# A change to a kernel

A Trainium2 kernel in Tile. Each change is traced through the code before it is run; then its result is given, and at the end why.

## The inputs

From the reference program:

~~~python
D_MODEL = 1024
BATCH = 1
SEQ = 256
DEPTH = 2
DEC_BATCH = 8
DEC_SEQ = 4
PAST_LEN = 1024
PAGE_SIZE = 128
N_META = 16
HEAD_DIM = 64
N_Q_HEADS = 8
N_KV_HEADS = 2
Q_PER_KV = N_Q_HEADS // N_KV_HEADS
ATTN_WIDTH = N_Q_HEADS * HEAD_DIM
KV_WIDTH = N_KV_HEADS * HEAD_DIM
WINDOW = 128
ATTN_BLOCK = 128
ROPE_THETA = 10000.0
D_RNN = D_MODEL
N_LRU_BLOCKS = 8
LRU_BLOCK = D_RNN // N_LRU_BLOCKS
CONV_W = 4
LRU_C = 8.0
D_FF = -(-8 * D_MODEL // (3 * 256)) * 256
LN_EPS = 1e-5
NEG_INF = -1e30
DEEPNORM_ALPHA = (2 * DEPTH) ** 0.25
DEEPNORM_BETA = (8 * DEPTH) ** -0.25
Q_END = ATTN_WIDTH
K_END = Q_END + KV_WIDTH
V_END = K_END + KV_WIDTH
XR_END = V_END + D_RNN
GATE_END = XR_END + D_RNN
GA_END = GATE_END + D_MODEL
D_IN = GA_END + D_MODEL
kernel_name = 'griffin_swa_sink_rglru_deepnorm_meta_step'
~~~

The reference program's inputs, by name, type and shape:

~~~text
x_prompt: float32 [1, 256, 1024]
x_sample: float32 [8, 4, 1024]
cache_win_k: float32 [2, 8, 128, 2, 64]
cache_win_v: float32 [2, 8, 128, 2, 64]
state_conv: float32 [2, 8, 3, 1024]
state_lru: float32 [2, 8, 1024]
meta_tokens: float32 [16, 1024]
w_in: float32 [2, 1024, 4864]
w_attn_proj: float32 [2, 512, 1024]
w_lru_proj: float32 [2, 1024, 1024]
w_out: float32 [2, 1024, 1024]
attn_sinks: float32 [2, 8]
conv_w: float32 [2, 4, 1024]
conv_b: float32 [2, 1024]
lru_wa: float32 [2, 8, 128, 128]
lru_ba: float32 [2, 1024]
lru_wx: float32 [2, 8, 128, 128]
lru_bx: float32 [2, 1024]
lru_lambda: float32 [2, 1024]
ln1_g: float32 [2, 1024]
ln1_b: float32 [2, 1024]
w_ffn_in: float32 [2, 1024, 5632]
w_ffn_out: float32 [2, 2816, 1024]
ln2_g: float32 [2, 1024]
ln2_b: float32 [2, 1024]
~~~

## The kernel

This version passes the check below.

~~~python
import functools
import itertools
import math
from contextlib import ExitStack
import concourse.bass as bass
import concourse.tile as tile
from concourse import mybir
F32 = mybir.dt.float32
F32R = mybir.dt.float32r
BF = mybir.dt.bfloat16
AF = mybir.ActivationFunctionType
OP = mybir.AluOpType
AX = mybir.AxisListType
D = 1024
T = 304
NMETA = 16
SEQ = 256
NP = NMETA + SEQ
NB = 8
NS = 4
WIN = 128
DFF = 2816
DEPTH = 2
ALPHA = (2 * DEPTH) ** 0.25
EPS = 1e-5
EXT = 3 + NP + 7 * NB
CW = EXT - 3
SAMP0 = NP + 3
NVEC = 12
CW0, CB, BA, BX, LAM, G1, B1, G2, B2 = 0, 4, 5, 6, 7, 8, 9, 10, 11
BIG = -8e30
PLAN = (
    dict(a0=10, ad=2, c0=14, cd=1, g0=18, gd=0.75, r=23.5, p0=29.5, pd=1, m0=33.5, sx=21.5, vt=8),
    dict(a0=12, ad=3.5, c0=13.5, cd=1.5, g0=16.5, gd=1.25, r=26, p0=26, pd=2.25, m0=30, sx=9, vt=8),
)
LRU_AT = {("ga", 3): 0, ("ga", 5): 1, ("ga", 7): 2, ("gate", 1): 3}
GROUP = (("k", 0), ("v", 0), ("q", 0), ("q", 1))
NWARM = 8
NC = 2
HOOK = 4
BEHIND = ((0, 3, 4, 5), (0, 4, 7, 9))
FINISH = ((), (), (), range(8), (), ())
PIECES = (0, 1, 2)
LO_POOL = frozenset()
ON_POOL = {("conv", 1), ("fo", 1), ("gb", 0), ("gg", 0), ("gg", 1), ("gh", 0), ("gh", 1), ("gh4", 0), ("radd", 1), ("sq", 1), ("sum", 0), ("sum", 1), ("x0", 0)}
TAIL = (0, 2, 3, 5, 4, 1, 6, 7)
POOL_OFF = (1, 3, 4, 6, 7)
POOL_MUL = (3, 4, 6, 7)
DVE_AFF = (1, 2, 4, 5, 7)
RAW, WB, SLOTS = 3, 5, 51
FPARTS = ((0, 8), (8, 14), (14, 22))
LAG = 1
NGA = (2, 2)
def ffn_order():
    order, due = [], {min(b + LAG, 22): (a, b) for a, b in FPARTS}
    for f in range(2, 23):
        if f in due:
            order.append(due[f])
        if f < 22:
            order.append(f)
    return order
def unit_list():
    units = []
    for l in range(DEPTH):
        def w_in(col):
            return [("w_in", l, k, col) for k in range(8)]
        for p in range(4):
            units.append(("m", [("w_in", l, k, c) for k in (2 * p, 2 * p + 1) for c in GROUP]))
        for t in (2, 3):
            units.append(("m", w_in(("q", t))))
        for t in range(NGA[l]):
            units.append(("m", w_in(("ga", t))))
        for t in range(8):
            units.append(("m", w_in(("xr", t))))
        for c in ("ga", "gate", "gl"):
            for t in range(NGA[l] if c == "ga" else 0, 8):
                units.append(("m", w_in((c, t))))
                j = LRU_AT.get((c, t))
                if j is not None:
                    units.append(("l", [("lru", l, 2 * j + i, w) for i in range(2) for w in range(2)]))
        for t in range(0, 8, 2):
            units.append(("m", [("ap", l, k, t + i) for i in range(2) for k in range(4)]))
        for t in range(8):
            units.append(("m", [("rp", l, k, t) for k in range(8)]))
        for t in range(8):
            units.append(("m", [("out", l, k, t) for k in range(8)]))
        for p in range(4):
            units.append(("m", [("fi", l, k, h * 22 + f) for k in (2 * p, 2 * p + 1) for f in (0, 1) for h in (0, 1)]))
        for f in ffn_order():
            if isinstance(f, tuple):
                units += [("m", [("fo", l, k, t) for k in range(*f)]) for t in range(8)]
            else:
                units += [("m", [("fi", l, k, h * 22 + f) for k in range(8)]) for h in range(2)]
    return units
def chunk_list(units):
    chunks, u = [], 0
    while u < len(units):
        c, n = [], 0
        while u < len(units) and n + len(units[u][1]) <= 16:
            n += len(units[u][1])
            c.append(u)
            u += 1
        chunks.append(c)
    return chunks
UNITS = unit_list()
CHUNKS = chunk_list(UNITS)
def trunk_kernel(ctx, tc, I, O):
    nc = tc.nc
    dve, act, pe, pool, sp = nc.vector, nc.scalar, nc.tensor, nc.gpsimd, nc.sync
    consts = ctx.enter_context(tc.tile_pool(name="consts", bufs=1))
    wpool = ctx.enter_context(tc.tile_pool(name="wpool", bufs=1))
    slots = ctx.enter_context(tc.tile_pool(name="slots", bufs=1))
    small = ctx.enter_context(tc.tile_pool(name="small", bufs=1))
    psum = ctx.enter_context(tc.tile_pool(name="psum", bufs=1, space=bass.MemoryType.PSUM))
    LA = WB - 1
    def slot(name, shape, dt=F32):
        n = 1
        for s in shape[1:]:
            n *= s
        assert n <= 2 * EXT, (name, shape)
        t = slots.tile([128, 2 * EXT], dt, name=name, tag="s", bufs=SLOTS)
        v = t[:, :n]
        if len(shape) == 3:
            v = v.rearrange("p (a b) -> p a b", a=shape[1])
        elif len(shape) == 4:
            v = v.rearrange("p (a b c) -> p a b c", a=shape[1], b=shape[2])
        return v
    def bank(name="ps"):
        return psum.tile([128, 512], F32, name=name, tag="p", bufs=8)
    def tiny(tag, n, dt=F32, bufs=4):
        return small.tile([128, n], dt, name=nm(tag), tag=tag, bufs=bufs)
    def on(key, l):
        return pool if (key, l) in ON_POOL else dve
    uid = [0]
    def nm(s):
        uid[0] += 1
        return f"{s}_{uid[0]}"
    offs, o = [], 0
    for c in CHUNKS:
        offs.append(o)
        o += 128 * 128 * sum(len(UNITS[u][1]) for u in c)
    chunk_of = {u: i for i, c in enumerate(CHUNKS) for u in c}
    raw, parts = {}, {}
    state = {"chunk": 0, "unit": 0}
    def load_chunk():
        i = state["chunk"]
        if i >= len(CHUNKS):
            return
        state["chunk"] += 1
        n = 128 * sum(len(UNITS[u][1]) for u in CHUNKS[i])
        t = wpool.tile([128, 2048], F32, name=f"raw{i}", tag="raw", bufs=RAW)
        src = bass.AP(tensor=I["wts"].tensor, offset=I["wts"].offset + offs[i], ap=[[n, 128], [1, n]])
        if i == 0:
            for a, b in ((0, 512), (512, 1024), (1024, n)):
                sp.dma_start(t[:, a:b], src[:, a:b])
                if a == 0:
                    for h in range(2):
                        sp.dma_start(xt[0][:, h], I["xT"][0][:, h])
                elif a == 512:
                    sp.dma_start(xt[1], I["xT"][1])
        elif i == 1:
            for a, b in ((0, 1024), (1024, n)):
                sp.dma_start(t[:, a:b], src[:, a:b])
        else:
            sp.dma_start(t[:, :n], src)
        raw[i] = t
    def prep(between=()):
        u = state["unit"]
        state["unit"] += 1
        kind, tiles = UNITS[u]
        i = chunk_of[u]
        o = 128 * sum(len(UNITS[x][1]) for x in CHUNKS[i] if x < u)
        n = 128 * len(tiles)
        if kind == "l":
            hi = slot(nm("lwh"), [128, n], F32R)
            lo = slot(nm("lwl"), [128, n], F32R)
        else:
            hi = wpool.tile([128, 1024], F32R, name=nm("wh"), tag="wh", bufs=WB)
            lo = wpool.tile([128, 1024], F32R, name=nm("wl"), tag="wl", bufs=WB)
        pieces = 2 if u in PIECES else 1
        for p in range(pieces):
            s = slice(p * n // pieces, (p + 1) * n // pieces)
            r = raw[i][:, o + s.start:o + s.stop]
            act.activation(hi[:, s], r, AF.Copy)
            (pool if u in LO_POOL else dve).tensor_sub(lo[:, s], r, hi[:, s].bitcast(F32))
            for f in between[p:p + 1]:
                f()
        parts[u] = (hi, lo)
        if u == CHUNKS[i][-1]:
            del raw[i]
            load_chunk()
    main_units = [u for u, x in enumerate(UNITS) if x[0] == "m"]
    order = {u: j for j, u in enumerate(main_units)}
    def ahead(u):
        j = min(order[u] + LA, len(main_units) - 1)
        while state["unit"] <= main_units[j]:
            prep()
    warm = slot("warm", [128, 512], BF)
    dve.memset(warm, 0.0)
    wps = bank("warmps")
    for _ in range(NWARM):
        pe.matmul(wps, warm[:, :128], warm, start=True, stop=True)
    xt = []
    for j in range(4):
        t = slot(f"xt{j}", [128, 2, T])
        xt.append(t)
    load_chunk()
    sp.dma_start(xt[2], I["xT"][2])
    load_chunk()
    sp.dma_start(xt[3], I["xT"][3])
    def const(name, shape, dt=F32, eng=None):
        t = consts.tile(shape, dt, name=name)
        (eng or sp).dma_start(t, I[name])
        return t
    load_chunk()
    identf = const("identf", [128, 128])
    identb = const("identb", [128, 128], BF)
    cvec = const("cvec", [128, DEPTH, NVEC, 8])
    sinks = const("sinks", [128, DEPTH, 9])
    mask1 = const("mask1", [128, 144], BF)
    mask2 = const("mask2", [128, 256], BF)
    mask0 = const("mask0", [16, 16], BF)
    masks = const("masks", [128, 2, 160], BF)
    stc = const("stc", [128, DEPTH, 8, NB, 3])
    sth = const("sth", [128, DEPTH, 8, NB])
    cache = {}
    def load_cache(l):
        for n, w in (("kc", WIN + NS), ("vc", 128)):
            for j in range(2):
                cache[n, j] = slot(nm(n), [128, 4, w])
        for j in range(2):
            sp.dma_start(cache["kc", j][:, :, :WIN], I["kcache"][l][:, 4 * j:4 * j + 4])
            sp.dma_start(cache["vc", j], I["vcache"][l][:, 4 * j:4 * j + 4])
    def load_rope():
        t = slot(nm("rope"), [128, 2, T])
        sp.dma_start(t, I["rope"])
        return t[:, 0, :], t[:, 1, :]
    ones = consts.tile([128, 128], F32, name="ones")
    dve.memset(ones, 1.0 / D)
    onesm = consts.tile([128, 128], F32, name="onesm")
    dve.memset(onesm, -1.0 / D)
    onesc = consts.tile([128, 128], F32, name="onesc")
    dve.memset(onesc, 1.0 / (128 * NC))
    eps = consts.tile([128, 1], F32, name="eps")
    dve.memset(eps, EPS)
    qblk = consts.tile([128, NB, 2, 4, NS], F32, name="qblk")
    dve.memset(qblk, 0.0)
    def vec(l, v, i):
        return cvec[:, l, v, i:i + 1]
    nsink = consts.tile([128, DEPTH, 9], F32, name="nsink")
    hb = consts.tile([128, DEPTH, 2, 8], F32, name="hb")
    sps = consts.tile([128, DEPTH, 8], F32, name="sps")
    ag = consts.tile([128, DEPTH, 4, 8], F32, name="ag")
    bch = consts.tile([128, DEPTH, 2, 8, 2], F32R, name="bch")
    bcl = consts.tile([128, DEPTH, 2, 8, 2], F32R, name="bcl")
    def derive():
        pool.tensor_scalar(nsink, sinks, -1.0, None, op0=OP.mult)
        pool.tensor_scalar(hb, cvec[:, :, BA:BX + 1, :], 0.5, None, op0=OP.mult)
        pool.tensor_scalar(ag, cvec[:, :, G1:B2 + 1, :], ALPHA, None, op0=OP.mult)
        for i, v in enumerate((B1, B2)):
            for j, w in enumerate((v, v - 1)):
                pool.tensor_copy(bch[:, :, i, :, j], cvec[:, :, w, :])
                pool.tensor_sub(bcl[:, :, i, :, j], cvec[:, :, w, :], bch[:, :, i, :, j].bitcast(F32))
        lam = cvec[:, :, LAM, :]
        w = consts.tile([128, 6, DEPTH, 8], F32, name="spw")
        e, z, z2, p, mx, sp_ = (w[:, i] for i in range(6))
        act.activation(e, lam, AF.Abs)
        act.activation(e, e, AF.Exp, scale=-1.0)
        pool.tensor_scalar(z, e, 2.0, None, op0=OP.add)
        dve.reciprocal(z, z)
        pool.tensor_mul(z, z, e)
        pool.tensor_mul(z2, z, z)
        pool.memset(p, 1.0 / 19)
        for n in range(17, 0, -2):
            pool.tensor_mul(p, p, z2)
            pool.tensor_scalar(p, p, 1.0 / n, None, op0=OP.add)
        pool.tensor_mul(p, p, z)
        pool.tensor_scalar(mx, lam, -1.0, 0.0, op0=OP.mult, op1=OP.max)
        pool.tensor_scalar(p, p, 2.0, None, op0=OP.mult)
        pool.tensor_add(sp_, p, mx)
        pool.tensor_scalar(sps, sp_, 2.0, None, op0=OP.mult)
    class Split:
        def __init__(self, name, width):
            self.name, self.width, self.pairs = name, width, {}
        def pair(self, j):
            if j not in self.pairs:
                self.pairs[j] = tuple(slot(nm(self.name + c), [128, 2, self.width], F32R) for c in "hl")
            return self.pairs[j]
        def at(self, k, cs):
            h, lo = self.pair(k // 2)
            return h[:, k % 2, cs], lo[:, k % 2, cs]
    class State:
        pass
    def split(parts, x, scale=None):
        h, lo = parts
        if scale is None:
            act.activation(h, x, AF.Copy)
            dve.tensor_sub(lo, x, h.bitcast(F32))
        else:
            act.activation(h, x, AF.Copy, scale=scale)
            dve.scalar_tensor_tensor(lo, x, scale, h.bitcast(F32), op0=OP.mult, op1=OP.subtract)
    def product(ps, n, u, i0, ks, xs, cs, start=True, stop=True):
        hi, lo = parts[u]
        for i, k in enumerate(ks):
            w = slice((i0 + i) * 128, (i0 + i + 1) * 128)
            xh, xl = xs.at(k, cs)
            first, last = start and i == 0, stop and i == len(ks) - 1
            pe.matmul(ps[:, :n], hi[:, w], xh, start=first, stop=False)
            pe.matmul(ps[:, :n], lo[:, w], xh, start=False, stop=False)
            pe.matmul(ps[:, :n], hi[:, w], xl, start=False, stop=last)
    X = []
    xs = Split("x", T)
    with tc.manual_schedule(engines={mybir.EngineType.Activation, mybir.EngineType.DVE}):
        def split_x(t):
            split(xs.at(t, slice(0, T)), xt[t // 2][:, t % 2, :])
        prep((lambda: split_x(0), lambda: split_x(1)))
        for t in range(2, 8):
            if t % 2 == 0:
                prep()
            split_x(t)
    def first_x():
        for j in range(4):
            x = slot(nm("X"), [128, 2, T])
            on("x0", 0).tensor_scalar(x, xt[j], ALPHA, None, op0=OP.mult)
            X.append(x)
        derive()
    un = iter(main_units)
    def job(name, n, src, cs, ks=range(8), fills=()):
        u = next(un)
        ahead(u)
        ps = bank(nm(name))
        ks, h = list(ks), (len(ks) + 1) // 2
        product(ps, n, u, 0, ks[:h], src, cs, stop=False)
        for f, a in fills:
            f(*a)
        product(ps, n, u, h, ks[h:], src, cs, start=False)
        return ps
    def grouped(name, cols, src, between=None):
        bs = [bank(nm(name)) for _ in cols]
        for p in range(4):
            u = next(un)
            ahead(u)
            hi, lo = parts[u]
            for i in range(2):
                k = 2 * p + i
                if k == HOOK and between is not None:
                    between()
                w = [slice((4 * i + c) * 128, (4 * i + c + 1) * 128) for c in range(4)]
                for c, (ccs, n) in enumerate(cols):
                    xh, xl = src.at(k, ccs)
                    pe.matmul(bs[c][:, :n], hi[:, w[c]], xh, start=k == 0, stop=False)
                    pe.matmul(bs[c][:, :n], lo[:, w[c]], xh, start=False, stop=False)
                for c, (ccs, n) in enumerate(cols):
                    xh, xl = src.at(k, ccs)
                    pe.matmul(bs[c][:, :n], hi[:, w[c]], xl, start=False, stop=k == 7)
        return bs
    before = R = off = fold = None
    for l in range(DEPTH):
        c0 = 0 if l == 0 else NMETA
        W = T - c0
        cs = slice(c0, T)
        allc = slice(0, T)
        last_layer = l == DEPTH - 1
        qr = [slot(nm("qr"), [128, 2, T]) for _ in range(2)]
        kr = slot(nm("kr"), [128, T])
        vt = slot(nm("vt"), [128, T])
        vz = slot(nm("vz"), [128, 2, 2, 128])
        v0 = slot(nm("v0"), [128, 2, 128])
        pool.memset(vz, 0.0)
        pool.memset(v0[:, 0], 0.0)
        cos, sin = load_rope()
        load_cache(l)
        def unfold(ps, n, ccs, out=None):
            if fold is None:
                return ps[:, :n]
            t = slot(nm("un"), [128, n])
            c2 = tiny("c2", 2)
            dve.tensor_copy(c2, ps[:, n:n + 2])
            dve.scalar_tensor_tensor(t, off[:, ccs], c2[:, 1:], ps[:, :n], op0=OP.mult, op1=OP.add)
            dve.tensor_mul(t, t, R[:, ccs])
            out = t if out is None else out
            act.activation(out, t, AF.Identity, bias=c2[:, :1])
            return out
        def rope(ps, out, ccs, n):
            ps = unfold(ps, n, ccs)
            sw = slot(nm("sw"), [128, T])
            for a, b in ((0, 32), (32, 0), (64, 96), (96, 64)):
                act.activation(sw[a:a + 32, :n], ps[b:b + 32, :n], AF.Copy)
            dve.tensor_mul(out, ps[:, :n], cos[:, ccs])
            on("sin", l).tensor_mul(sw[:, :n], sw[:, :n], sin[:, ccs])
            on("radd", l).tensor_add(out, out, sw[:, :n])
        def evac_k(ps):
            rope(ps, kr, allc, T)
            pool.dma_start(O["wkp"][l], kr[:, 144:272])
            for j in range(2):
                k = cache["kc", j]
                act.activation(k[:, :, WIN:], kr[:, NP + 16 * j:NP + 16 * j + 16].rearrange("p (b s) -> p b s", b=4), AF.Copy)
                pool.dma_start(O["wks"][l][:, 4 * j:4 * j + 4], k[:, :, NS:])
        def evac_v(ps):
            if fold is None:
                act.activation(vt, ps[:, :T], AF.Copy)
            else:
                unfold(ps, T, allc, vt)
        def v_turn():
            p = bank(nm("vT"))
            p3 = p.rearrange("p (a b) -> p a b", a=4)
            for j, (a, b) in enumerate(((0, 16), (16, 144), (144, 272), (272, 304))):
                pe.transpose(p3[:b - a, j, :], vt[:, a:b], identf)
            for g in range(2):
                d = slice(64 * g, 64 * g + 64)
                act.activation(vz[:, :, g, d], p3[:, 1:3, d], AF.Copy)
                act.activation(v0[32 * g:32 * g + 16, 0, d], p3[:16, 0, d], AF.Copy)
                pool.dma_start(O["wvp"][l][:, d], vz[:, 1, g, d])
            act.activation(v0[:32, 1, :], p3[:32, 3, :], AF.Copy)
            pool.dma_start(O["wvn"][l], v0[:32, 1, :])
            for j in range(2):
                pool.dma_start(O["wvs"][l][:, 4 * j:4 * j + 4], cache["vc", j][NS:])
        attn = Split("at", T)
        VN = v0[:, 1, :]
        BLK = {
            0: dict(q0=0, nq=16, keys=(0, 16), mask=mask0, first=True, v=()),
            1: dict(q0=16, nq=128, keys=(0, 144), mask=mask1, first=True, v=(0,)),
            2: dict(q0=144, nq=128, keys=(16, 272), mask=mask2, first=False, v=(0, 1)),
        }
        class Unit:
            stages = ("scores", "turn", "values")
            def __init__(self, b, ts):
                self.B, self.ts, self.nt = BLK[b], ts, len(ts)
            def scores(self):
                B, nt = self.B, self.nt
                nq, (k0, k1) = B["nq"], B["keys"]
                nk = k1 - k0
                p3 = [bank(nm("sc"))[:nq, :].rearrange("p (a b) -> p a b", a=nt)[:, :, :nk] for _ in range(2)]
                for p in p3:
                    pe.matmul(p, identb[:nq, :nq], B["mask"][:nq, None, :].to_broadcast([nq, nt, nk]),
                              start=True, stop=False, skip_group_check=True)
                for a, t in enumerate(self.ts):
                    for g in range(2):
                        gs = slice(64 * g, 64 * g + 64)
                        pe.matmul(p3[g][:, a, :], qr[t // 2][gs, t % 2, B["q0"]:B["q0"] + nq], kr[gs, k0:k1],
                                  start=False, stop=True, skip_group_check=True)
                w = tiny("aw", 40).rearrange("p (n g t) -> p n g t", n=5, g=2)[:nq, :, :, :nt]
                mx, neg, rs, es, rec = (w[:, n] for n in range(5))
                sk = nsink[:nq, l, :8].rearrange("p (g t) -> p g t", g=2)[:, :, self.ts[0]:self.ts[0] + nt]
                for g in range(2):
                    dve.tensor_reduce(mx[:, g], p3[g], axis=AX.X, op=OP.max)
                dve.scalar_tensor_tensor(neg, mx, -0.125, sk, op0=OP.mult, op1=OP.min)
                dve.tensor_sub(es, neg, sk)
                act.activation(es, es, AF.Exp)
                self.P = [slot(nm("P"), [128, nt, nk]) for _ in range(2)]
                for g in range(2):
                    for a in range(nt):
                        act.activation(self.P[g][:nq, a, :], p3[g][:, a, :], AF.Exp, bias=neg[:, g, a:a + 1],
                                       scale=0.125, accum_out=rs[:, g, a:a + 1])
                dve.tensor_add(es, es, rs)
                dve.reciprocal(rec, es)
                for g in range(2):
                    P = self.P[g][:nq]
                    dve.tensor_mul(P, P, rec[:, g, :, None].to_broadcast([nq, nt, nk]))
            def turn(self):
                B, nt = self.B, self.nt
                nq, nf, nv = B["nq"], 16 * B["first"], len(B["v"])
                n = nt * nq
                if nf:
                    self.F = slot(nm("PF"), [128, n])
                    pool.memset(self.F[:48], 0.0)
                self.PT = []
                for g in range(2):
                    p = bank(nm("pt"))
                    for j in range(nv):
                        for a in range(nt):
                            pe.transpose(p[:, j * n + a * nq:j * n + (a + 1) * nq],
                                         self.P[g][:nq, a, nf + 128 * j:nf + 128 * (j + 1)], identf[:nq, :nq])
                    if nf:
                        for a in range(nt):
                            pe.transpose(p[:16, nv * n + a * nq:nv * n + (a + 1) * nq], self.P[g][:nq, a, :16],
                                         identf[:nq, :nq])
                        act.activation(self.F[32 * g:32 * g + 16], p[:16, nv * n:(nv + 1) * n], AF.Copy)
                    if nv:
                        x = slot(nm("PT"), [128, nv, n])
                        act.activation(x, p[:, :nv * n].rearrange("p (a b) -> p a b", a=nv), AF.Copy)
                        self.PT.append(x)
            def values(self):
                B, nt = self.B, self.nt
                nq, q0 = B["nq"], B["q0"]
                o = bank(nm("o"))[:, :nt * nq]
                todo = [(vz[:, v, g, :], self.PT[g][:, j]) for j, v in enumerate(B["v"]) for g in range(2)]
                if B["first"]:
                    todo.append((v0[:48, 0, :], self.F[:48]))
                for i, (v, x) in enumerate(todo):
                    pe.matmul(o, v, x, start=i == 0, stop=i == len(todo) - 1)
                o = o.rearrange("p (a b) -> p a b", a=nt)
                for i in range(0, nt, 2):
                    split([x[:, :, q0:q0 + nq] for x in attn.pair(self.ts[i] // 2)], o[:, i:i + 2])
        class Sample:
            stages = ("scores", "turn", "values", "back")
            def scores(self):
                for g in range(2):
                    gs = slice(64 * g, 64 * g + 64)
                    for j in range(2):
                        act.activation(qblk[gs, :, g, 2 * j:2 * j + 2, :].rearrange("p b t s -> p t b s"),
                                       qr[j][gs, :, NP:].rearrange("p t (b s) -> p t b s", b=NB), AF.Copy)
                qf = qblk.rearrange("p b g t s -> p (b g t s)")
                ps = bank(nm("ss"))
                p3 = ps[:, :320].rearrange("p (a b) -> p a b", a=2)
                pe.matmul(p3, identb, masks, start=True, stop=False, skip_group_check=True)
                for h in range(2):
                    pe.matmul(p3[:, h, 128:], qf[:, h * 128:(h + 1) * 128], kr[:, NP:],
                              start=False, stop=True, skip_group_check=True)
                for b in range(NB):
                    r = slice(32 * (b % 4), 32 * (b % 4) + 32)
                    pe.matmul(p3[r, b // 4, :128], qf[:, b * 32:(b + 1) * 32], cache["kc", b // 4][:, b % 4, :WIN],
                              start=False, stop=True, skip_group_check=True)
                w = tiny("sw", 8)
                self.w = w
                dve.tensor_reduce(w[:, 0:2], p3, axis=AX.X, op=OP.max)
                dve.tensor_scalar(w[:, 2:4], w[:, 0:2], -0.125, nsink[:, l, 8:9], op0=OP.mult, op1=OP.min)
                self.P = slot(nm("sP"), [128, 2, 160])
                for h in range(2):
                    act.activation(self.P[:, h, :], p3[:, h, :], AF.Exp, bias=w[:, 2 + h:3 + h], scale=0.125,
                                   accum_out=w[:, 4 + h:5 + h])
                dve.tensor_scalar(w[:, 6:8], w[:, 2:4], sinks[:, l, 8:9], None, op0=OP.add)
                act.activation(w[:, 6:8], w[:, 6:8], AF.Exp)
            def turn(self):
                w = self.w
                dve.tensor_add(w[:, 4:6], w[:, 4:6], w[:, 6:8])
                dve.reciprocal(w[:, 4:6], w[:, 4:6])
                p = bank(nm("spt"))
                p3 = p.rearrange("p (a b) -> p a b", a=4)
                self.PT = slot(nm("sPT"), [128, 4, 128])
                for h in range(2):
                    pe.transpose(p3[:, h, :], self.P[:, h, :128], identf)
                    pe.transpose(p3[:32, 2 + h, :], self.P[:, h, 128:], identf)
                act.activation(self.PT[:, :2], p3[:, :2], AF.Copy)
                act.activation(self.PT[:32, 2:], p3[:32, 2:], AF.Copy)
            def values(self):
                p = bank(nm("so"))
                p3 = p[:, :256].rearrange("p (a b) -> p a b", a=2)
                for h in range(2):
                    pe.matmul(p3[:, h, :], self.PT[:32, 2 + h, :], VN[:32, :],
                              start=h == 0, stop=False, skip_group_check=True)
                for b in range(NB):
                    r = slice(32 * (b % 4), 32 * (b % 4) + 32)
                    pe.matmul(p3[r, b // 4, :], self.PT[:, b // 4, r], cache["vc", b // 4][:, b % 4, :],
                              start=False, stop=True, skip_group_check=True)
                self.O = slot(nm("sO"), [128, 2, 128])
                dve.tensor_mul(self.O, p3, self.w[:, 4:6, None].to_broadcast([128, 2, 128]))
            def back(self):
                p = bank(nm("sot"))
                for h in range(2):
                    pe.transpose(p[:, h * 128:(h + 1) * 128], self.O[:, h, :], identf)
                for g in range(2):
                    gs = slice(64 * g, 64 * g + 64)
                    for j in range(2):
                        src = p[gs, :256].rearrange("p (b g t s) -> p g t b s", b=NB, g=2, t=4)[:, g, 2 * j:2 * j + 2]
                        split([x[gs, :, NP:].rearrange("p t (b s) -> p t b s", b=NB) for x in attn.pair(j)], src)
        au = [Unit(1, (0, 1)), Unit(1, (2, 3)), Unit(2, (0, 1)), Unit(2, (2, 3))]
        if l == 0:
            au.insert(0, Unit(0, (0, 1, 2, 3)))
        au.insert(2, Sample())
        ext, xc, ta, tb, tv, gel = {}, {}, {}, {}, {}, {}
        xcs, rec = Split("xc", CW), Split("rec", T)
        cso = small.tile([128, 8, 27], F32, name=nm("cso"), tag="cso", bufs=1)
        hso = small.tile([128, 8, 9], F32, name=nm("hso"), tag="hso", bufs=1)
        lru_u = {l: [u for u in range(len(UNITS)) if UNITS[u][0] == "l" and UNITS[u][1][0][1] == l]}
        last_act = [None]
        def evac_xr(ps, t):
            j, i = divmod(t, 2)
            if i == 0:
                ext[j] = slot(nm("ext"), [128, 2, EXT])
                pool.memset(ext[j][:, :, 0:3], 0.0)
                pool.tensor_copy(ext[j][:, :, SAMP0:].rearrange("p a (b s) -> p a b s", b=NB)[:, :, :, 0:3],
                                 stc[:, l, 2 * j:2 * j + 2])
            e = ext[j][:, i]
            act.activation(e[:, 3:SAMP0], ps[:, :NP], AF.Copy)
            act.activation(e[:, SAMP0:].rearrange("p (b s) -> p b s", b=NB)[:, :, 3:],
                           ps[:, NP:T].rearrange("p (b s) -> p b s", b=NB), AF.Copy)
            if i == 1:
                pool.tensor_copy(cso[:, 2 * j:2 * j + 2, 0:3], ext[j][:, :, SAMP0 - 3:SAMP0])
                pool.tensor_copy(cso[:, 2 * j:2 * j + 2, 3:].rearrange("p a (b s) -> p a b s", b=NB),
                                 ext[j][:, :, SAMP0:].rearrange("p a (b s) -> p a b s", b=NB)[:, :, :, 4:])
                if j == 3:
                    pool.dma_start(O["cso"][l], cso)
        def conv(t):
            j, i = divmod(t, 2)
            if i == 0:
                xc[j] = slot(nm("xc"), [128, 2, CW])
            e, y = ext[j][:, i], xc[j][:, i]
            on("conv", l).tensor_scalar(y, e[:, 0:CW], vec(l, CW0, t), vec(l, CB, t), op0=OP.mult, op1=OP.add)
            for n in range(1, 4):
                dve.scalar_tensor_tensor(y, e[:, n:n + CW], vec(l, CW0 + n, t), y, op0=OP.mult, op1=OP.add)
            split(xcs.at(t, slice(0, CW)), y)
        def gates(t):
            j, i = divmod(t, 2)
            if i == 0:
                ta[j] = slot(nm("ta"), [128, 2, CW])
                tb[j] = slot(nm("tb"), [128, 2, CW])
                tv[j] = slot(nm("tv"), [128, 2, CW])
            hi, lo = parts[lru_u[l][j]]
            pp = []
            for w in range(2):
                p = bank(nm("rg"))
                ws = slice((2 * i + w) * 128, (2 * i + w + 1) * 128)
                xh, xl = xcs.at(t, slice(0, CW))
                pe.matmul(p[:, :CW], hi[:, ws], xh, start=True, stop=False)
                pe.matmul(p[:, :CW], lo[:, ws], xh, start=False, stop=False)
                pe.matmul(p[:, :CW], hi[:, ws], xl, start=False, stop=True)
                pp.append(p)
            a, b, v = ta[j][:, i], tb[j][:, i], tv[j][:, i]
            act.activation(a, pp[0][:, :CW], AF.Tanh, scale=0.5, bias=hb[:, l, 0, t:t + 1])
            act.activation(v, pp[1][:, :CW], AF.Tanh, scale=0.5, bias=hb[:, l, 1, t:t + 1])
            on("gb", l).tensor_scalar(b, a, 1.0, sps[:, l, t:t + 1], op0=OP.add, op1=OP.mult)
            if i == 1:
                act.activation(ta[j], tb[j], AF.Exp, scale=-2.0)
                last_act[0] = act.activation(tb[j], tb[j], AF.Tanh)
            dve.scalar_tensor_tensor(v, v, 1.0, xc[j][:, i], op0=OP.add, op1=OP.mult)
        def root():
            with tc.issue_after(last_act[0].ins):
                for j in range(4):
                    act.activation(tb[j], tb[j], AF.Sqrt, scale=0.25)
        def post(j):
            a, b, v = ta[j], tb[j], tv[j]
            dve.scalar_tensor_tensor(b, a, 1.0, b, op0=OP.add, op1=OP.mult)
            on("bv", l).tensor_mul(v, b, v)
            dve.memset(a[:, :, SAMP0 - 1:CW:7], 0.0)
            dve.tensor_copy(v[:, :, SAMP0 - 1:CW:7], sth[:, l, 2 * j:2 * j + 2, :])
            for i in range(2):
                dve.tensor_tensor_scan(b[:, i], a[:, i], v[:, i], 0.0, op0=OP.mult, op1=OP.add)
            pool.tensor_copy(hso[:, 2 * j:2 * j + 2, 0:1], b[:, :, NP - 1:NP])
            pool.tensor_copy(hso[:, 2 * j:2 * j + 2, 1:], b[:, :, SAMP0 + 3::7])
            if j == 3:
                pool.dma_start(O["hso"][l], hso)
        def evac_gate(ps, t):
            j, i = divmod(t, 2)
            if i == 0:
                gel[j] = slot(nm("gel"), [128, 2, T])
            act.activation(gel[j][:, i, cs], ps[:, :W], AF.Gelu_apprx_tanh)
        def merge_rec(j):
            g, h = gel[j], tb[j]
            on("gh", l).tensor_mul(g[:, :, c0:NP], g[:, :, c0:NP], h[:, :, c0:NP])
            g4 = g[:, :, NP:].rearrange("p a (b s) -> p a b s", b=NB)
            for i in range(2):
                hv = bass.AP(tensor=h.tensor, offset=h[:, i, SAMP0:].offset, ap=[list(h.ap[0]), [7, NB], [1, NS]])
                on("gh4", l).tensor_mul(g4[:, i], g4[:, i], hv)
            split([x[:, :, cs] for x in rec.pair(j)], g[:, :, cs])
        tga, tgl = {}, {}
        def evac_tanh(store, ps, t):
            j, i = divmod(t, 2)
            if i == 0:
                store[j] = slot(nm("tg"), [128, 2, T])
            y = store[j][:, i, cs]
            if fold is None:
                act.activation(y, ps[:, :W], AF.Tanh, scale=0.5)
            else:
                c2 = tiny("c2", 2)
                dve.tensor_copy(c2[:, 1:], ps[:, W + 1:W + 2])
                dve.tensor_scalar(c2[:, :1], ps[:, W:W + 1], 0.5, None, op0=OP.mult)
                dve.scalar_tensor_tensor(y, off[:, cs], c2[:, 1:], ps[:, :W], op0=OP.mult, op1=OP.add)
                dve.tensor_mul(y, y, R[:, cs])
                act.activation(y, y, AF.Tanh, scale=0.5, bias=c2[:, :1])
        fill = {}
        def at(s, f, *a):
            fill.setdefault(math.floor(2 * s) / 2, []).append((f, a))
        P = PLAN[l]
        at(P["vt"], v_turn)
        steps = [(P["a0"] + i * P["ad"] + d, -n, getattr(u, x))
                 for i, u in enumerate(au) for n, (d, x) in enumerate(zip(BEHIND[l], u.stages))]
        for s, _, f in sorted(steps, key=lambda e: e[:2]):
            at(s, f)
        for t in range(8):
            at(P["c0"] + t * P["cd"], conv, t)
            at(P["g0"] + t * P["gd"], gates, t)
        at(P["r"], root)
        for j in range(4):
            at(P["p0"] + P["pd"] * j, post, j)
            at(P["m0"] + P["pd"] * j, merge_rec, j)
        def finish_x(xs, ts):
            for t in ts:
                z = X[t // 2][:, t % 2, :]
                h, lo = xs.at(t, allc)
                g, b = vec(l - 1, G2, t), vec(l - 1, B2, t)
                on("fo", l).tensor_add(z, z, off)
                on("fr", l).tensor_mul(z, z, R)
                act.activation(h, z, AF.Identity, scale=g, bias=b)
                dve.tensor_scalar(z, z, g, b, op0=OP.mult, op1=OP.add)
                dve.tensor_sub(lo, z, h.bitcast(F32))
        def scale_x():
            for j in range(4):
                on("sx", l).tensor_scalar(X[j], X[j], ALPHA, None, op0=OP.mult)
        nb = 0 if fold is None else 2
        first = xs if fold is None else fold
        fall, fcs = slice(0, T + nb), slice(c0, T + nb)
        def outer_spread():
            nonlocal R, off
            if l > 0:
                R, off = before.spread()
        bs = grouped("g", ((fall, T + nb),) * 2 + ((fcs, W + nb),) * 2, first, outer_spread)
        if l == 0:
            first_x()
        if l > 0:
            xs = Split("x", T)
            at(P["sx"], scale_x)
        evacs = [lambda: evac_k(bs[0]), lambda: evac_v(bs[1])]
        evacs += [lambda t=t: rope(bs[2 + t], qr[0][:, t, cs], cs, W) for t in range(2)]
        evacs += [lambda t=t: rope(job("q", W + nb, first, fcs), qr[1][:, t, cs], cs, W) for t in range(2)]
        for f, ts in zip(evacs, FINISH):
            f()
            if l > 0:
                finish_x(xs, ts)
        for t in range(NGA[l]):
            evac_tanh(tga, job("ga", W + nb, first, fcs), t)
        fold = None
        jobs = [("xr", t) for t in range(8)] + [("ga", t) for t in range(NGA[l], 8)]
        jobs += [("gate", t) for t in range(8)] + [("gl", t) for t in range(8)]
        for s, (name, t) in enumerate(jobs, 6 + NGA[l]):
            for f, a in fill.get(s, []):
                f(*a)
            ccs, n = (allc, T) if name == "xr" else (cs, W)
            ps = job(name, n, xs, ccs, fills=fill.get(s + 0.5, ()))
            if name == "xr":
                evac_xr(ps, t)
            elif name == "gate":
                evac_gate(ps, t)
            else:
                evac_tanh(tga if name == "ga" else tgl, ps, t)
        for t in range(8):
            if t % 2 == 0:
                u = next(un)
                ahead(u)
            ps = bank(nm("ap"))
            product(ps, W, u, 4 * (t % 2), range(4), attn, cs)
            g = tga[t // 2][:, t % 2, cs]
            dve.scalar_tensor_tensor(g, g, 1.0, ps[:, :W], op0=OP.add, op1=OP.mult)
        mg = Split("mg", T)
        for t in range(8):
            ps = job("rp", W, rec, cs)
            g = tgl[t // 2][:, t % 2, cs]
            dve.scalar_tensor_tensor(g, g, 1.0, ps[:, :W], op0=OP.add, op1=OP.mult)
            on("gg", l).tensor_add(g, g, tga[t // 2][:, t % 2, cs])
            h, lo = mg.at(t, cs)
            act.activation(h, g, AF.Copy, scale=0.5)
            dve.scalar_tensor_tensor(lo, g, 0.5, h.bitcast(F32), op0=OP.mult, op1=OP.subtract)
        def residual(src, ks, norm):
            for t in range(8):
                ps = job("rs", W, src, cs, ks)
                z = X[t // 2][:, t % 2, cs]
                if norm is not None:
                    norm.before(t)
                dve.tensor_add(z, z, ps[:, :W])
                if norm is not None:
                    norm.take(t)
        class Norm:
            def __init__(self, g=None, bh=None, bl=None):
                self.g, self.d, self.cols = g, None, (cs, W)
                if g is not None:
                    self.d = Split("d", T + 2)
                    self.bs = bh, bl
            def before(self, t):
                if t == NC:
                    cm = bank(nm("cm"))
                    pe.matmul(cm[:, :W], onesc, self.first, start=True, stop=True)
                    self.c = slot(nm("c"), [128, W])
                    act.activation(self.c, cm[:, :W], AF.Copy)
                    self.sum = slot(nm("acc"), [128, W])
                    dve.scalar_tensor_tensor(self.sum, self.c, -float(NC), self.first, op0=OP.mult, op1=OP.add)
            def take(self, t):
                z = X[t // 2][:, t % 2, cs]
                if t == 1:
                    self.first = slot(nm("acc"), [128, W])
                    dve.tensor_add(self.first, X[0][:, 0, cs], z)
                elif 1 < t < NC:
                    dve.tensor_add(self.first, self.first, z)
                if t >= NC:
                    self.center(t - NC)
                if t == 7:
                    for k in range(8 - NC, 8):
                        self.center(k)
            def center(self, t):
                z = X[t // 2][:, t % 2, cs]
                dve.tensor_sub(z, z, self.c)
                if self.d is not None:
                    if t % 2 == 0:
                        for x, b in zip(self.d.pair(t // 2), self.bs):
                            pool.tensor_copy(x[:, :, T:], b[:, t:t + 2].bitcast(F32))
                    split(self.d.at(t, cs), z, vec(l, self.g, t))
                e = slot(nm("e"), [128, W])
                act.activation(e, z, AF.Square)
                if t == 6:
                    act.activation(tiny("pre", 1), e[:, :1], AF.Sqrt)
                late = t == 7 and self.d is None
                if t >= NC and not late:
                    on("sum", l).tensor_add(self.sum, self.sum, z)
                if t == 0:
                    self.sq = e
                elif late:
                    self.e = e
                else:
                    on("sq", l).tensor_add(self.sq, self.sq, e)
            def spread(self, side=()):
                cs, W = self.cols
                mp, vp = bank(nm("mean")), bank(nm("var"))
                if self.d is None:
                    pe.matmul(mp[:, :W], onesm, self.sum, start=True, stop=False)
                    pe.matmul(mp[:, :W], onesm, X[3][:, 1, cs], start=False, stop=True)
                    pe.matmul(vp[:, :W], ones, self.sq, start=True, stop=False)
                    pe.matmul(vp[:, :W], ones, self.e, start=False, stop=True)
                else:
                    pe.matmul(mp[:, :W], onesm, self.sum, start=True, stop=True)
                    pe.matmul(vp[:, :W], ones, self.sq, start=True, stop=True)
                off = self.c
                act.activation(off, mp[:, :W], AF.Copy)
                R = slot(nm("R"), [128, W])
                act.activation(R, mp[:, :W], AF.Square)
                side = iter(side)
                for f in itertools.islice(side, 1):
                    f()
                dve.tensor_sub(R, vp[:, :W], R)
                act.activation(R, R, AF.Sqrt, bias=eps)
                for f in side:
                    f()
                dve.reciprocal(R, R)
                return R, off
        n1 = Norm(G1, bch[:, l, 0], bcl[:, l, 0])
        residual(mg, range(8), n1)
        d = n1.d
        dcs = slice(c0, T + 2)
        inner = Split("f", T)
        def swiglu(f, b1, b2):
            c2 = tiny("c2", 4)
            t1 = slot(nm("u"), [128, 2, W])
            for i, b in enumerate((b1, b2)):
                dve.tensor_copy(c2[:, 2 * i:2 * i + 2], b[:, W:W + 2])
                dve.scalar_tensor_tensor(t1[:, i], off, c2[:, 2 * i + 1:2 * i + 2], b[:, :W], op0=OP.mult, op1=OP.add)
            dve.tensor_mul(t1, t1, R[:, None, :].to_broadcast([128, 2, W]))
            act.activation(t1[:, 0], t1[:, 0], AF.Silu, bias=c2[:, :1])
            dve.scalar_tensor_tensor(t1[:, 1], t1[:, 1], c2[:, 2:3], t1[:, 0], op0=OP.add, op1=OP.mult)
            split(inner.at(f, cs), t1[:, 1])
        def next_x(t):
            z = X[t // 2][:, t % 2, cs]
            on("no", l).tensor_add(z, z, off)
            on("nr", l).tensor_mul(z, z, R)
            act.activation(z, z, AF.Identity, scale=ag[:, l, 0, t:t + 1], bias=ag[:, l, 1, t:t + 1])
        def inner_spread():
            nonlocal R, off
            R, off = n1.spread()
        bs = grouped("g", ((dcs, W + 2),) * 4, d, inner_spread)
        for f in range(2):
            swiglu(f, *bs[2 * f:2 * f + 2])
        n2 = Norm() if last_layer else Norm(G2, bch[:, l, 1], bcl[:, l, 1])
        for f in ffn_order():
            if isinstance(f, tuple):
                residual(inner, range(*f), n2 if f[1] == 22 else None)
                continue
            swiglu(f, job("f", W + 2, d, dcs), job("f", W + 2, d, dcs))
            if f < 6:
                next_x(2 * (f - 2))
                next_x(2 * (f - 2) + 1)
        before, fold = n2, n2.d
        if last_layer:
            with tc.manual_schedule(engines={mybir.EngineType.Activation, mybir.EngineType.DVE, mybir.EngineType.Pool}):
                def shift(t):
                    z = X[t // 2][:, t % 2, cs]
                    (pool if t in POOL_OFF else dve).tensor_add(z, z, n2.c)
                R, off = n2.spread([functools.partial(shift, t) for t in range(8)])
                for i, t in enumerate(TAIL):
                    z = X[t // 2][:, t % 2, cs]
                    g, b = vec(l, G2, t), vec(l, B2, t)
                    (pool if t in POOL_MUL else dve).tensor_mul(z, z, R)
                    if t in DVE_AFF:
                        dve.tensor_scalar(z, z, g, b, op0=OP.mult, op1=OP.add)
                    else:
                        act.activation(z, z, AF.Identity, scale=g, bias=b)
                    if t < 2:
                        sp.dma_start(O["y"][0][:, t], z)
                    elif t ^ 1 in TAIL[:i]:
                        sp.dma_start(O["y"][t // 2], X[t // 2][:, :, cs])
def pack_weights(w_in, w_ap, w_rp, w_out, wa, wx, w_fi, w_fo):
    import numpy as np
    base = {"k": 512, "v": 640, "xr": 768, "gate": 1792, "ga": 2816, "gl": 3840}
    def tile_of(t):
        name, l, k, c = t
        if name == "w_in":
            rows = w_in[l, k * 128:(k + 1) * 128]
            if c[0] == "q":
                a = c[1] * 64
                return np.concatenate([rows[:, a:a + 64], rows[:, a + 256:a + 320]], 1)
            a = base[c[0]] + 128 * c[1]
            return rows[:, a:a + 128]
        if name == "lru":
            return (wa, wx)[c][l, k]
        if name == "ap":
            a = k * 64
            rows = np.concatenate([w_ap[l, a:a + 64], w_ap[l, a + 256:a + 320]], 0)
            return rows[:, c * 128:(c + 1) * 128]
        w = {"rp": w_rp, "out": w_out, "fi": w_fi, "fo": w_fo}[name]
        return w[l, k * 128:(k + 1) * 128, c * 128:(c + 1) * 128]
    out = []
    for c in CHUNKS:
        out.append(np.concatenate([tile_of(t) for u in c for t in UNITS[u][1]], 1).reshape(-1))
    return np.concatenate(out)
def constants():
    import numpy as np
    import ml_dtypes
    bf = ml_dtypes.bfloat16
    pos = np.concatenate([np.arange(NP), np.tile(1024 + np.arange(NS), NB)]).astype(np.float32)
    inv = (np.float32(10000.0) ** (-np.arange(32, dtype=np.float32) / np.float32(32))).astype(np.float32)
    ang = pos[None, :] * inv[:, None]
    c, s = np.cos(ang).astype(np.float32), np.sin(ang).astype(np.float32)
    rope = np.stack([np.tile(c, (4, 1)), np.concatenate([-s, s, -s, s], 0)], 1)
    q, k = np.arange(128)[:, None], np.arange(128)[None, :]
    def m(valid):
        return np.where(valid, 0.0, BIG).astype(bf)
    c0 = np.arange(16)[None, :]
    mask1 = np.concatenate([m(c0 > q - 112), m(k <= q)], 1)
    mask2 = np.concatenate([m(k > q), m(k <= q)], 1)
    mask0 = m(c0 <= np.arange(16)[:, None])
    row = np.arange(128)
    s_, b4 = row % 4, row // 32
    ms = []
    for h in range(2):
        old = k > s_[:, None]
        j = np.arange(32)
        new = ((j // 4)[None, :] == (4 * h + b4)[:, None]) & ((j % 4)[None, :] <= s_[:, None])
        ms.append(m(np.concatenate([old, new], 1)))
    return dict(rope=rope, identf=np.eye(128, dtype=np.float32), identb=np.eye(128, dtype=np.float32).astype(bf),
                mask1=mask1, mask2=mask2, mask0=mask0, masks=np.stack(ms, 1))
def kernel(x_prompt, x_sample, cache_win_k, cache_win_v, state_conv, state_lru, meta_tokens, w_in,
           w_attn_proj, w_lru_proj, w_out, attn_sinks, conv_w, conv_b, lru_wa, lru_ba, lru_wx, lru_bx,
           lru_lambda, ln1_g, ln1_b, w_ffn_in, w_ffn_out, ln2_g, ln2_b):
    import numpy as np
    import concourse.bacc as bacc
    from concourse.bass_utils import run_bass_kernel_spmd
    A = np.asarray
    ca = np.ascontiguousarray
    x = np.concatenate([A(meta_tokens), A(x_prompt)[0], A(x_sample).reshape(NB * NS, D)], 0)
    def cols(v):
        return A(v).reshape(DEPTH, 8, 128).transpose(2, 0, 1)
    cw = A(conv_w)
    vecs = [cols(cw[:, n]) for n in range(4)] + [cols(v) for v in (
        conv_b, lru_ba, lru_bx, lru_lambda, ln1_g, ln1_b, ln2_g, ln2_b)]
    sk = A(attn_sinks)
    rows = np.tile(np.repeat(np.arange(8), NS), 4)
    sinks = np.concatenate([np.broadcast_to(sk[None], (128, DEPTH, 8)), sk[:, rows].T[:, :, None]], 2)
    feeds = dict(
        wts=pack_weights(*(A(w) for w in (w_in, w_attn_proj, w_lru_proj, w_out, lru_wa, lru_wx, w_ffn_in, w_ffn_out))),
        xT=ca(x.T.reshape(4, 2, 128, T).transpose(0, 2, 1, 3)),
        cvec=ca(np.stack(vecs, 2)),
        sinks=ca(sinks),
        stc=ca(A(state_conv).reshape(DEPTH, NB, 3, 8, 128).transpose(4, 0, 3, 1, 2)),
        sth=ca(A(state_lru).reshape(DEPTH, NB, 8, 128).transpose(3, 0, 2, 1)),
        kcache=ca(A(cache_win_k).reshape(DEPTH, NB, WIN, 128).transpose(0, 3, 1, 2)),
        vcache=ca(A(cache_win_v).reshape(DEPTH, NB, WIN, 128).transpose(0, 2, 1, 3)),
        **constants())
    feeds = {n: ca(a) for n, a in feeds.items()}
    outs = dict(y=(4, 128, 2, T - NMETA), wkp=(DEPTH, 128, WIN), wvp=(DEPTH, WIN, 128),
                wks=(DEPTH, 128, NB, WIN), wvs=(DEPTH, WIN - NS, NB, 128), wvn=(DEPTH, NB * NS, 128),
                cso=(DEPTH, 128, 8, 27), hso=(DEPTH, 128, 8, 9))
    nc = bacc.Bacc("TRN2", target_bir_lowering=False, num_devices=1)
    I = {n: nc.dram_tensor(f"in_{n}", a.shape, mybir.dt.from_np(a.dtype), kind="ExternalInput").ap()
         for n, a in feeds.items()}
    O = {n: nc.dram_tensor(f"out_{n}", s, F32, kind="ExternalOutput").ap() for n, s in outs.items()}
    with tile.TileContext(nc) as tc:
        with ExitStack() as ctx:
            trunk_kernel(ctx, tc, I, O)
    r = run_bass_kernel_spmd(nc, [{f"in_{n}": a for n, a in feeds.items()}], core_ids=[0])
    got = {n: A(r.results[0][f"out_{n}"]) for n in outs}
    y = got["y"].transpose(3, 0, 2, 1).reshape(T - NMETA, D)
    wkp = got["wkp"].transpose(0, 2, 1).reshape(DEPTH, 1, WIN, 2, 64)
    wvp = got["wvp"].reshape(DEPTH, 1, WIN, 2, 64)
    wks = got["wks"].transpose(0, 2, 3, 1).reshape(DEPTH, NB, WIN, 2, 64)
    wvs = np.concatenate([got["wvs"].transpose(0, 2, 1, 3), got["wvn"].reshape(DEPTH, NB, NS, 128)], 2)
    cso, hso = got["cso"], got["hso"]
    conv = cso.transpose(0, 3, 2, 1).reshape(DEPTH, 27, D)
    hh = hso.transpose(0, 3, 2, 1).reshape(DEPTH, 9, D)
    return (ca(y[:SEQ].reshape(1, SEQ, D)), ca(y[SEQ:].reshape(NB, NS, D)), ca(wkp), ca(wvp),
            ca(conv[:, None, :3]), ca(hh[:, None, 0]), ca(wks),
            ca(wvs.reshape(DEPTH, NB, WIN, 2, 64)), ca(conv[:, 3:].reshape(DEPTH, NB, 3, D)), ca(hh[:, 1:]))
~~~

## The check

Each version is built for the chip and then run in the instruction-level simulator with its race detector on. The run must end, and the outputs must be finite and agree with the reference within bounds. A version can fail by a data race, a semaphore race, a deadlock, NaN or inf, wrong values, a read of memory that it has not written, or a refusal by the build. The simulator fills memory that was never written with NaN and refuses most reads of bytes that still belong to an earlier tile. Tile gives a tile its slot at its first write; tiles of one tag take their slots in the order in which the code first writes them, while other ready work may be reordered; a deadlock over slots is found when the kernel is built.

## Change 1, to the kernel above

~~~diff
--- before.py
+++ after.py
@@ -33,7 +33,8 @@
     dict(a0=10, ad=2, c0=14, cd=1, g0=18, gd=0.75, r=23.5, p0=29.5, pd=1, m0=33.5, sx=21.5, vt=8),
     dict(a0=12, ad=3.5, c0=13.5, cd=1.5, g0=16.5, gd=1.25, r=26, p0=26, pd=2.25, m0=30, sx=9, vt=8),
 )
-LRU_AT = {("ga", 3): 0, ("ga", 5): 1, ("ga", 7): 2, ("gate", 1): 3}
+LRU_AT = ({("ga", 3): 0, ("ga", 5): 1, ("ga", 7): 2, ("gate", 1): 3},
+          {("xr", 7): 0, ("ga", 5): 1, ("ga", 7): 2, ("gate", 1): 3})
 GROUP = (("k", 0), ("v", 0), ("q", 0), ("q", 1))
 NWARM = 8
 NC = 2
@@ -50,7 +51,7 @@
 RAW, WB, SLOTS = 3, 5, 51
 FPARTS = ((0, 8), (8, 14), (14, 22))
 LAG = 1
-NGA = (2, 2)
+NGA = (2, 4)
 def ffn_order():
     order, due = [], {min(b + LAG, 22): (a, b) for a, b in FPARTS}
     for f in range(2, 23):
@@ -70,12 +71,10 @@
             units.append(("m", w_in(("q", t))))
         for t in range(NGA[l]):
             units.append(("m", w_in(("ga", t))))
-        for t in range(8):
-            units.append(("m", w_in(("xr", t))))
-        for c in ("ga", "gate", "gl"):
+        for c in ("xr", "ga", "gate", "gl"):
             for t in range(NGA[l] if c == "ga" else 0, 8):
                 units.append(("m", w_in((c, t))))
-                j = LRU_AT.get((c, t))
+                j = LRU_AT[l].get((c, t))
                 if j is not None:
                     units.append(("l", [("lru", l, 2 * j + i, w) for i in range(2) for w in range(2)]))
         for t in range(0, 8, 2):
~~~

### Trace

1. The hunks in order.
 - `LRU_AT` becomes a pair of dicts. Layer 1 has `("xr", 7): 0` where layer 0 keeps `("ga", 3): 0`.
 - `NGA = (2, 4)`: layer 1 runs four "ga" products ahead of "xr". This touches the tanh tiles `tg` (tag "s"), `fold`, PSUM tag "p", and the loop start `6 + NGA[l]`.
 - `unit_list` folds the "xr" loop into the common loop, with `LRU_AT[l].get((c, t))`. This touches weight order, chunks and `parts`.

2. Does weight order still match consumption? Layer 1 units are four groups, q2, q3, ga0..3, xr0..7, lru0, ga4, ga5, lru1, ga6, ga7, lru2, gate0, gate1, lru3, and so on. The kernel takes four groups, two q jobs, `for t in range(NGA[l])` gives ga0..3, then `jobs` gives xr0..7 and `("ga", t) for t in range(NGA[l], 8)`, which is ga4..7. They agree. Layer 0 has no "xr" key, so its order is unchanged. `pack_weights` walks the same `CHUNKS`, and a chunk holding xr7 plus lru0 is 8 + 4 = 12 tiles, within 16. Closed.

3. Are the lru weights in `parts` before `gates`? Layer 1 job numbers are now xr0..7 at 10..17, ga4..7 at 18..21, gate at 22..29, gl at 30..37. `ahead` goes four main units on, so lru0 is prepared when ga4 (18) is in reach, at job 14. `gates(0)` is at 16.5. lru1 precedes ga6 (20), so it is prepared at 16; `gates(2)` is at 19. lru2 precedes gate0 (22), prepared at 18; `gates(4)` is at 21.5. lru3 precedes gate2 (24), prepared at 20; `gates(6)` is at 24. Closed.

4. Does each conv follow its xr? xr t is issued at 10 + t. `conv` t is at 13.5 + 1.5t: conv 0 at 13.5, conv 3 at 18 after xr3 at 13, conv 7 at 24 after xr7 at 17. Closed.

5. Do ga2 and ga3 take the folded form correctly? They run before `fold = None`, so `evac_tanh` goes to its else branch. `job("ga", W + nb, first, fcs)` has W = 288 and nb = 2, so 290 columns, within a 512-column bank. `ps[:, W + 1:W + 2]` is column 289, which the product wrote. `R` and `off` exist from `outer_spread`. One more `tg` slot is live early. Roughly: d 8, xs 8, X 4, qr 2, kr, vt, vz, v0, rope, cache 4, off, R, tg 2 make 35 of 51 before temporaries. d is last read at ga3, before the first ext. No slot cycle appears.

6. Does every fill still have a job number that runs it? Fills are fetched only by `fill.get(s, [])` and `fill.get(s + 0.5, ())`, for s from `enumerate(jobs, 6 + NGA[l])`. With NGA[1] = 4 the first s is 10; it had been 8. `PLAN[1]` is unchanged: `sx=9` and `vt=8`. So `at(P["vt"], v_turn)` stores under key 8.0 and `at(P["sx"], scale_x)` under 9.0, and neither is ever fetched in layer 1. No other line drains `fill`. Layer 0 starts at 8 and runs `vt=8`; its `sx` is not registered because of `if l > 0`.

7. What does the lost `v_turn` leave unwritten? In layer 1, `vz` is zeroed by `pool.memset(vz, 0.0)` and `v0[:, 0]` by `pool.memset(v0[:, 0], 0.0)`. The only writer of `v0[:, 1]` is `act.activation(v0[:32, 1, :], p3[:32, 3, :], AF.Copy)`, inside `v_turn`. Reader: `VN = v0[:, 1, :]`, used in `Sample.values` as `VN[:32, :]`, the moving operand of the first matmuls there. `Sample` is inserted at index 2 of `au`, so its scores are at 12 + 2·3.5 = 19 and its values at 19 + 7 = 26, inside 10..37. That matmul therefore runs on bytes that this tile never wrote. `v0` is a tag "s" slot, 51 of them recycled all through layer 0, so those columns hold an earlier tile's bytes, or NaN if the slot was never filled that far.

8. Other effects: layer 1 prompt attention uses zero values from `vz`, outputs `wvp[1]`, `wvn[1]` and `wvs[1]` receive no DMA, and X is not multiplied by ALPHA before `next_x`'s residual. These would be wrong or NaN outputs at the end, later than the read. The earlier `Unit.values` matmuls read zeros, which is finite. The unread `vt` makes no reader wait.

9. Ranking: the read of `v0[:32, 1, :]` is certain on any schedule and is met mid-run, before any output comparison. Forecast: the simulator refuses the stale or unwritten read in layer 1's `Sample.values`; wrong values and unwritten outputs rank behind it.

Verdict before the run: it reads memory that it has not written, or goes out of bounds (chance of passing: 2 in 100).

### Result

The version read memory that it had not written, or went out of bounds.

~~~text
RuntimeError: Attempt to read data for sbuf tensor v0_681_5230 (id: 603) accessed memory that's potentially conflicting with
  - fh_525_4047 (line 120, 
~~~

## Trying a fix

Steps 6 and 7 found it: `v0_681_5230` (id 603) is the `v0` that layer 1's `v_turn` never filled; `fh_525_4047` is an `inner` tile, likely layer 0's, on those bytes. The message is cut after "line 120,". Both keys, `vt` and `sx`, must reach 10.

~~~diff
--- before.py
+++ after.py
@@ -32,5 +32,5 @@
 PLAN = (
     dict(a0=10, ad=2, c0=14, cd=1, g0=18, gd=0.75, r=23.5, p0=29.5, pd=1, m0=33.5, sx=21.5, vt=8),
-    dict(a0=12, ad=3.5, c0=13.5, cd=1.5, g0=16.5, gd=1.25, r=26, p0=26, pd=2.25, m0=30, sx=9, vt=8),
+    dict(a0=12, ad=3.5, c0=13.5, cd=1.5, g0=16.5, gd=1.25, r=26, p0=26, pd=2.25, m0=30, sx=11, vt=10),
 )
 LRU_AT = ({("ga", 3): 0, ("ga", 5): 1, ("ga", 7): 2, ("gate", 1): 3},
~~~

`v_turn` now runs before job 10, ahead of the first scores at 12 and values at 19; `scale_x` runs at 11, after `finish_x` and long before `next_x` and the residual. All other layer 1 keys lie within 12 to 36.5, so each is fetched. `v_turn` takes one PSUM bank and no "s" slot, and releases `vt` before the first `ext`. From job 18 on, the job numbers are as before. What remains is a slot cycle or race exposed by the reordered jobs, which seems unlikely. Chance of passing: 91 in 100.

The patched version passed the check.

The run confirms that `vt=10` and `sx=11` restore both callbacks; the two were not tested apart, nor was the version run on a chip. This cures the fault and adds no order: `v_turn` again stands right before xr0 and `scale_x` right before xr1, so nothing of the change is given up. The keys remain absolute; deriving them from `6 + NGA[l]`, or asserting in `at` that the key is reached, would mend the weak place.

## Why change 1 failed

A stored callback exists in the program only if its key equals a job number, or a job number plus a half, that the loop visits; `fill.get` ignores every other key. The rule comes from the kernel's own code. Before the change layer 1's loop began at 8, so both keys were met.

A chip would be harmed too: the program lacks these instructions, so layer 1 uses stale sample values, zero prompt values and an unscaled residual, and `wvp[1]`, `wvn[1]` and `wvs[1]` are never stored (not run).

The trace in hindsight. Step 6 decided it and step 7 named the failing read.

Step 8 is false in one place: "X is not multiplied by ALPHA before `next_x`'s residual". The missing factor first meets `residual(mg, range(8), n1)`; `next_x` runs afterwards and applies ALPHA itself through `ag`.

Step 2 also names a chunk that does not exist: `chunk_list` fills one chunk with xr6 and xr7, 16 tiles, so layer 1's lru0 opens the next and shares its 12 tiles with ga4; the limit of 16 still holds.

The other numbers recount: lru preparation at 14, 16, 18 and 20, conv 7 at 24, 290 columns, and a 35-slot sum. The result settles step 7's alternative of earlier bytes or NaN in favour of earlier bytes. The patched version's pass bears out step 5's "No slot cycle appears" with both callbacks present. The other faults of step 8 were not seen alone; the patched version lacks them, since the same line restores `v_turn` and `scale_x`.

To carry over. When a change moves the first index of a loop that fetches callbacks by key, compare every stored key with the new range. A key that the loop does not visit is dropped without error, so look for what its callback alone wrote, scaled or stored.
